# A change to a kernel

A Trainium2 kernel in raw Bass. Each change is traced through the code before it is run; then its result is given, and at the end why.

## The inputs

From the reference program:

~~~python
D_MODEL = 1024
BATCH = 1
SEQ = 256
DEPTH = 1
CHUNK = 64
N_META = 16
Q_BLOCK = 128
SB_HEADS = 8
SB_HEAD_DIM = 64
SB_WIDTH = SB_HEADS * SB_HEAD_DIM
MLA_HEADS = 8
MLA_Q_LORA = 384
MLA_KV_LORA = 256
MLA_NOPE = 64
MLA_ROPE = 32
MLA_V = 64
MLA_WIDTH = MLA_HEADS * MLA_V
ROPE_THETA = 10000.0
N_BRANCH = 2
IN_COLS = 3 * SB_WIDTH + MLA_Q_LORA + MLA_KV_LORA + MLA_ROPE + N_BRANCH * D_MODEL
D_FF = 2816
EPS = 1e-6
NEG_INF = -1e30
PAD_CHUNK_ID = 2 ** 30
N_HEADS = 8
HEAD_DIM = 64
ATTN_WIDTH = N_HEADS * HEAD_DIM
CONV_WIDTH = D_MODEL // 2
CONV_KERNEL = 31
N_EXPERTS = 32
TOP_K = 4
D_EXPERT = D_MODEL
SWIGLU_LIMIT = 7.0
SWIGLU_ALPHA = 1.702
MOE_BLOCK = 128
RMS_EPS = 1e-5
LN_EPS = 1e-5
N_MOD = 6
COL_SIZES = (CONV_WIDTH, CONV_WIDTH,
             ATTN_WIDTH, ATTN_WIDTH, ATTN_WIDTH,
             N_HEADS,
             D_MODEL, D_MODEL)
IN_COLS_2 = sum(COL_SIZES)
_drawn_inputs = setup_inputs
def setup_inputs(seed=0):
    out = dict(first_inputs(seed))
    for name, value in second_inputs(seed + 1).items():
        if name != "x":
            out[name + "_2"] = value
    return out
def setup_inputs(seed=0):
    import zlib
    import numpy as np
    out = dict(_drawn_inputs(seed))
    spreads = {}
    factors = {'ffn1_pre_g': 3.162,
     'ffn1_post_g': 4.167,
     'mix_pre_g': 2.759,
     'b_gate': 7.509,
     'q_norm_g': 8.0,
     'kv_norm_g': 8.0,
     'mix_post_g': 3.677,
     'ffn2_pre_g': 5.335,
     'ffn2_post_g': 7.506,
     'b_ada_2': 3.853,
     'norm1_g_2': 8.0,
     'conv_b_2': 55.12,
     'conv_ln_g_2': 38.978,
     'conv_ln_b_2': 64.0,
     'norm2_g_2': 3.195,
     'b_router_2': 29.313,
     'b_exp_in_2': 23.69,
     'b_exp_out_2': 64.0}
    for name, (base, spread) in spreads.items():
        noise = np.random.default_rng([zlib.crc32(name.encode()), seed]).standard_normal(out[name].shape)
        drawn = base * np.exp(spread * noise) if base else spread * noise
        out[name] = __import__('jax').numpy.asarray(drawn.astype(out[name].dtype))
    for name, factor in factors.items():
        out[name] = (out[name] * factor).astype(out[name].dtype)
    return out
~~~

## The kernel

This version passes the check below. Parts that the changes do not touch are left out, as marked.

~~~python
import concourse.bass as bass
from concourse import mybir
from concourse.alu_op_type import AluOpType as ALU
from contextlib import ExitStack
import numpy as np
P = 128
D = 1024
KD = D // P
SEQ = 256
META = 16
TOK = SEQ + META
FF = 2816
NF = FF // P
HEADS = 8
# ... lines 15 to 26 left out
BLK = 16
# ... lines 28 to 86 left out
CONST = {}
# ... lines 88 to 92 left out
        CONST[name] = (at, n)
        at += n
    return at
NCONST = _const_columns()
# ... lines 97 to 120 left out
    put("cos", np.tile(np.concatenate([np.cos(ang), np.cos(ang)]), (4, 1)))
    put("sin", np.tile(np.concatenate([-np.sin(ang), np.sin(ang)]), (4, 1)))
# ... lines 123 to 130 left out
def build(nc, xT_in, stream, ada, c_in, cols_in, const_in, w_exp_in, w_exp_out, b_exp, out):
# ... lines 132 to 138 left out
    with ctx:
        def sb(name, shape, dt=f32):
            return ctx.enter_context(nc.sbuf_tensor(name, shape, dt))
        def sem(name):
            return ctx.enter_context(nc.semaphore(name))
# ... lines 144 to 167 left out
        cst = sb("cst", [P, NCONST])
# ... lines 169 to 175 left out
        bank = [ctx.enter_context(nc.psum_tensor(f"bank{i}", [P, 512], f32)) for i in range(8)]
        def const(name, lo=0, hi=None, rows=P):
            at, n = CONST[name]
            return cst[0:rows, at + lo:at + (n if hi is None else hi)]
        def vec(name, i=0, n=1, rows=P):
            at, _ = COLS[name]
            return col[0:rows, at + i:at + i + n]
# ... lines 183 to 232 left out
        lat = a.take(7, TOK)
# ... lines 234 to 237 left out
        lat_sq = arena[:, a.at:a.at + 5 * TOK].rearrange("p (a b) -> p a b", a=5)
        graw = a.take(16, SEQ)
        uq = a.take(8, SEQ)
        kn = a.take(4, TOK)
        v2 = a.take(3, 512)
        t_e = a.take(2, 640)
# ... lines 244 to 251 stand in the diff
        y_area_at = ring_at + (SLOTS - 1) * PIECE * 4
        y_hi, y_lo = [at_place(f"y_sb_{n}", [P, 4, SEQ], f32r, over=y_area_at + i * 4096)[0]
                      for i, n in enumerate(("hi", "lo"))]
        sb_at = arena_at + 7 * TOK * 4
        yy_hi, yy_lo = [at_place(f"y_mla_{n}", [P, 4, SEQ], f32r, over=sb_at + i * 4096)[0]
                        for i, n in enumerate(("hi", "lo"))]
# ... lines 258 to 271 left out
        lfn = a.take(2, HEADS)
# ... lines 273 to 288 left out
        dead = CONST["cap"][0]
        y2 = cst[:, dead:dead + 4 * SEQ].rearrange("p (a b) -> p a b", a=4)
        assert dead + 4 * SEQ <= CONST["sel"][0]
# ... lines 292 to 296 left out
        S = a.take(2, SLOT_TOK)
# ... lines 298 to 307 left out
        gl, gs, hm = (cst[:, dead + 512 * i:dead + 512 * i + 512] for i in range(3))
# ... lines 309 to 344 left out
        dve_chain = sem("dve_chain")
# ... lines 346 to 364 left out
        AT = {
# ... lines 366 to 372 left out
            proj: bases(("lat", 7), ("qk", 8), ("v", 1), ("uq", 8), ("ukv", 5), ("gates", 16), ("o1", 8),
# ... lines 374 to 385 left out
        hid_split = sem("hid_split")
        w_high = sem("w_high")
        w_split = sem("w_split_pool")
        w_lower = sem("w_lower_dve")
        down_ready = sem("down_ready")
        down_out = sem("down_out")
# ... lines 392 to 397 stand in the diff
        la_ready = sem("la_ready")
        cap_done = sem("cap_done")
        at_done = sem("at_done")
        av_done = sem("av_done")
        y_out = sem("y_out")
        y_part = {n: sem(f"y_lower_{n}") for n in ("sb", "mla")}
        soft = {k: {n: sem(f"{n}_{k}") for n in ("scores", "maxed", "exped", "normed", "pt", "pt_v", "pt_a",
# ... lines 405 to 411 stand in the diff
        conv_out = sem("conv_out")
        logf_ready = sem("logf_ready")
        logf_t = sem("logf_t")
        logf_n = sem("logf_n")
        f_sums = sem("f_sums")
        f_out = sem("f_out")
# ... lines 418 to 456 left out
        def real(x):
            return x[:, META:TOK]
        block = ctx.enter_context(nc.Block())
        @block.sync
        def _(sp):
# ... lines 462 to 469 left out
            for p in range(DENSE):
# ... lines 471 to 478 left out
                if p == 3:
                    sp.dma_start(cst[:, NFIRST:], const_in[:, NFIRST:]).then_inc(const_rest, 16)
# ... lines 481 to 536 left out
        def _(pe):
# ... lines 538 to 558 left out
            def ffn(f, at, lo):
                w = TOK - lo
                base = f * NF
                def first_tiles():
# ... lines 563 to 565 left out
                    for k in range(KD):
                        pe.wait_ge(x_split, AT[x_split]["f2_pre"] + k + 1)
                        for j in range(2):
                            for g in range(2):
                                c0 = (g * KD + k) * P
# ... lines 571 to 577 left out
                def up_tile(j, piece, hid_at, first=False):
                    pe.wait_ge(w_lower, piece)
                    pe.wait_ge(hid_ready, hid_at)
                    for g in range(2):
                        for k in range(KD):
                            c0 = (g * KD + k) * P
# ... lines 584 to 601 left out
                for m in range(KD):
                    pe.wait_ge(down_out, f * KD + m + 1)
                    for k in range(NF):
                        p, c0 = at_block // BLK, at_block % BLK * P
# ... lines 606 to 695 left out
            for i in range(4, 7):
                pe.wait_ge(evac["lat"], (i - 3) if i < 6 else 5)
                tile(cur, bank[i % 2][:, 0:TOK], lambda k: split_x(k, 0, TOK), KD, proj)
            for i in range(8):
                if i >= 2:
                    pe.wait_ge(evac["qk"], i - 1)
                lo = META if i < 4 else 0
                tile(cur, bank[2 + i % 2][:, 0:TOK - lo], lambda k: split_x(k, lo, TOK), KD, proj)
            pe.wait_ge(evac["lat"], 7)
            v_parts = ((META, P), (META + P, P), (0, META))
            natural(cur, KD, [(bank[4 + t][0:n, :], lambda k, c0=c0, n=n: split_x(k, c0, c0 + n))
                              for t, (c0, n) in enumerate(v_parts)], proj)
# ... lines 708 to 714 left out
            for i in range(8):
                if i >= 2:
                    pe.wait_ge(evac["uq"], i - 1)
                tile(cur, bank[2 + i % 2][:, 0:SEQ], lambda k: lat[:, k, META:TOK], 3, proj)
            pe.wait_ge(n_out, AT[n_out]["ckv"] + 2)
            for i in range(4):
                if i >= 2:
                    pe.wait_ge(evac["ukv"], i - 1)
                tile(cur, bank[i % 2][:, 0:TOK], lambda k: lat[:, 3 + k, :], 2, proj)
            pe.wait_ge(evac["v"], 3)
            natural(cur, 2, [(bank[4 + t][0:n, :], lambda k, c0=c0, n=n: lat[:, 3 + k, c0:c0 + n])
                             for t, (c0, n) in enumerate(v_parts)], proj)
            pe.wait_ge(evac["uq"], 8)
            pe.wait_ge(evac["ukv"], 7)
            def gate_tile(i, which):
                if i >= 2:
                    pe.wait_ge(evac[which], i - 1)
                tile(cur, bank[6 + i % 2][:, 0:SEQ], lambda k: split_x(k, META, TOK) if which == "gates"
                     else split_x(k, 0, SEQ), KD, proj)
            def gate_half(i, part):
                if part == 0 and i >= 2:
                    pe.wait_ge(evac["gates"], i - 1)
                for k in range(part * KD // 2, (part + 1) * KD // 2):
                    _, parts, back = cur.take()
                    begin, last = three(bank[6 + i % 2][:, 0:SEQ], *parts, *split_x(k, META, TOK), k == 0, k == KD - 1)
# ... lines 740 to 744 left out
            def rows(x, j, n=64):
                return x[64 * j:64 * j + n]
            def z(h):
# ... lines 748 to 752 left out
                kk, qq = rows(sb_k[:, m, :], j), rows(sb_q[:, m, :], j)
                mm(X[:, 0:256], kk[:, META:META + P], qq, start=True, stop=False, tile_position=pos,
                   skip_group_check=True)
                mm(X[:, 256:384], kk[:, META + P:TOK], qq[:, P:SEQ], start=False, stop=False, tile_position=pos,
                   skip_group_check=True)
                mm(Y[0:META, 0:256], kk[:, 0:META], qq, start=True, stop=False, tile_position=pos,
                   skip_group_check=True).then_inc(z_ready, 1)
            def suffix(h):
                pe.wait_ge(sp_done, h + 1)
                X, Y, sp_ = bank[h % 2], bank[2 + h % 2], t_sp[:, h % 2, :]
                tri, no = const("neg_tri_ge"), const("neg_ones")
                kw = dict(start=False, skip_group_check=True)
# ... lines 765 to 767 left out
                mm(Y[0:META, 0:256], no[:, 0:META], sp_[:, 0:256], stop=False, **kw)
                mm(Y[0:META, 128:256], no[:, 0:META], sp_[:, 256:384], stop=False, **kw)
                mm(Y[0:META, 0:256], const("neg_tri_ge", 0, META, META), sp_[0:META, 384:640], stop=True,
                   **kw).then_inc(la_ready, 1)
            def pv(h, v, ready, parts):
# ... lines 773 to 775 left out
                for n, (vt, n_rows, ap, lo) in enumerate(parts):
                    last = mm(o[:, lo:SEQ], v[0:n_rows, vt, 64 * h:64 * h + 64], ap,
                              start=(n == 0), stop=(n == len(parts) - 1), tile_position=pos,
                              skip_group_check=True)
                last.then_inc(ready, 1)
            def av(h):
# ... lines 782 to 785 left out
                pv(h, sb_v, av_done,
                   ((0, P, t[:, 0:256], 0), (1, P, t[:, 256:384], P), (2, META, t[0:META, 384:640], 0)))
            gi = 0
            z(0)
            for h in range(HEADS):
                gate_half(gi, 0)
                if h + 1 < HEADS:
# ... lines 793 to 795 left out
                gi += 1
                if h:
                    av(h - 1)
            av(HEADS - 1)
            def scores_mla(h):
                m, j = h // 2, h % 2
                if h >= 2:
# ... lines 803 to 818 stand in the diff
                pe.wait_ge(s["normed"], h + 1)
                if h:
                    pe.wait_ge(s["pt_v"], h)
                    if kind == "mla":
                        pe.wait_ge(s["pt_a"], h)
                for o, i in parts:
                    last = nc.tensor.transpose(o, i, const("ident"))
                last.then_inc(s["pt"], 1)
            def pt_mla(h):
                p = p_sb[:, h % 2, :]
                b2, b3 = bank[2], bank[3]
                transposes("mla", h, p, ((b3[0:META, 0:P], p[:, 0:META]), (b2[:, 0:P], p[:, META:144]),
                                         (b3[0:META, P:256], p[:, 144:160]), (b2[:, P:256], p[:, 160:288]),
                                         (b2[:, 256:384], p[:, 288:416])))
            def pv_mla(h):
# ... lines 834 to 841 left out
                pv(h, v2, s["pv"],
                   ((0, P, t[:, 0:256], 0), (1, P, t[:, 256:384], P), (2, META, t[0:META, 384:640], 0)))
            scores_mla(0)
            for h in range(HEADS):
                gate_half(gi, 0)
                if h + 1 < HEADS:
# ... lines 848 to 853 left out
            pv_mla(HEADS - 1)
# ... lines 855 to 875 left out
            ffn(1, FFN2_AT, META)
# ... lines 877 to 888 left out
            for k in range(KD):
                last = mm(bank[6][0:HEADS, 0:SEQ], vec("w_f", k * HEADS, HEADS), x_mix2[:, k, :],
                          start=(k == 0), stop=(k == KD - 1))
            last.then_inc(proj, 1)
            kw = dict(skip_group_check=True)
# ... lines 894 to 915 left out
            def scores_fa(h):
# ... lines 917 to 919 left out
                Bk = bank[h % 2]
                q_, k_ = rows(q2[:, m, :], j), rows(k2[:, m, :], j)
                for t, (c0, n) in enumerate(((0, P), (P, SEQ))):
                    mm(Bk[:, c0:c0 + n], q_[:, t * P:t * P + P], k_[:, 0:n], start=True, stop=False,
                       tile_position=(64 * j, 0), skip_group_check=True)
                    mm(Bk[:, c0:c0 + n], const("sel", h * P, h * P + P, HEADS), neg_f[0:8, 0:n],
                       start=False, stop=False, skip_group_check=True)
                    last = mm(Bk[:, c0 + n - P:c0 + n], ident_b[:, :], causal_b[:, :],
                              start=False, stop=True, skip_group_check=True)
# ... lines 929 to 1023 left out
            def first(e, ks):
                for k in ks:
                    pe.wait_ge(in_place, e * SLOTS + (k + 1))
                    for gu in range(2):
                        for j, pos, pr in halves:
                            c0 = gu * D + j * 512
# ... lines 1030 to 1072 left out
            with pe.Fori(0, n_blocks) as g:
                e = pe.value_load(block_i[0:1, bass.ds(g, 1)], min_val=0, max_val=E - 1)
                pe.wait_ge(m_oh1, g + 1)
                for gu in range(2):
                    for j, pos, pr in halves:
                        c0 = gu * D + j * 512
# ... lines 1079 to 1106 left out
                for k in range(KD):
# ... lines 1108 to 1110 left out
                    for j, pos, pr in halves:
                        c0 = (k % 2) * D + j * 512
# ... lines 1113 to 1124 left out
        def _(act):
            A = nc.scalar.activation
            act.dma_start(cst[:, 0:NFIRST], const_in[:, 0:NFIRST]).then_inc(const_sem, 16)
# ... lines 1128 to 1140 left out
            def squares(n, tiles, src, after=None, first=0):
                for m in range(tiles):
# ... lines 1143 to 1152 left out
            def split_piece(p, it=None):
# ... lines 1154 to 1157 left out
                A(w_hi[:, BUF[p], :], ring[:, p % RING, :], ACT.Copy).then_inc(w_high, 1)
            def split_input(n, x, width, lo=0):
                for m in range(KD):
                    act.wait_ge(n_out, AT[n_out][n] + m + 1)
                    A(x_hi[:, m, lo:lo + width], x[:, m, 0:width], ACT.Copy).then_inc(x_high, 1)
# ... lines 1163 to 1170 left out
            def ffn(f, at, w):
# ... lines 1172 to 1187 left out
                for i in range(NF, FFN_PIECES):
                    split_piece(at + i + 2)
                    while m < KD and (m + 1) * NF <= (i - NF + 1) * BLK:
# ... lines 1191 to 1193 left out
                        A(nrm[:, m, 0:w], b, ACT.Copy).then_inc(down_out, 1)
# ... lines 1195 to 1215 left out
            for i in range(7):
                two_ahead(i, MIX1_AT, MIX1_AT + MIX1_PROJ - 1)
                act.wait_ge(proj, AT[proj]["lat"] + i + 1)
                A(lat[:, i, :], bank[i if i < 4 else i % 2][:, 0:TOK], ACT.Copy).then_inc(evac["lat"], 1)
            act.wait_ge(evac["lat"], 5)
            for i in range(8):
                two_ahead(7 + i, MIX1_AT, MIX1_AT + MIX1_PROJ - 1)
                act.wait_ge(proj, AT[proj]["qk"] + i + 1)
                if i < 4:
                    A(sb_q[:, i, :], bank[2 + i % 2][:, 0:SEQ], ACT.Copy, scale=0.125).then_inc(evac["qk"], 1)
                else:
                    A(sb_k[:, i - 4, :], bank[2 + i % 2][:, 0:TOK], ACT.Copy).then_inc(evac["qk"], 1)
                if i == 2:
                    for m in range(5):
                        lo = META if m < 3 else 0
                        A(lat_sq[:, m, 0:TOK - lo], lat[:, m, lo:TOK], ACT.Square).then_inc(n_sq, 1)
# ... lines 1232 to 1235 left out
            act.wait_ge(proj, AT[proj]["v"] + 1)
            for t, n in enumerate((P, P, META)):
                A(sb_v[0:n, t, :], bank[4 + t][0:n, :], ACT.Copy).then_inc(evac["v"], 1)
            for i in range(8):
                act.wait_ge(proj, AT[proj]["uq"] + i + 1)
                A(uq[:, i, :], bank[2 + i % 2][:, 0:SEQ], ACT.Copy).then_inc(evac["uq"], 1)
# ... lines 1242 to 1248 stand in the diff
            def gate_evac(i, which):
                act.wait_ge(proj, AT[proj][which] + i + 1)
                if which == "gates":
                    A(graw[:, i, :], bank[6 + i % 2][:, 0:SEQ], ACT.Identity,
                      bias=vec("b_gate", i)).then_inc(evac[which], 1)
                else:
                    A(graw2[:, i, :], bank[6 + i % 2][:, 0:SEQ], ACT.Copy).then_inc(evac[which], 1)
            def open_gates(which, gr, tiles=range(KD)):
                use(ACT.Sigmoid)
                act.wait_ge(evac[which], 16)
                for m in tiles:
                    A(gr[:, m, :], gr[:, m, :], ACT.Sigmoid)
                    A(gr[:, 8 + m, :], gr[:, 8 + m, :], ACT.Sigmoid).then_inc(gates_ready, 1)
            def softplus_part(h):
# ... lines 1263 to 1265 left out
                link(A(e_[0:META, 384:640], Y[0:META, 0:256], ACT.Abs))
                for func, kw in ((ACT.Exp, dict(scale=-1.0)), (ACT.Ln, dict(bias=const("one")))):
                    A(e_[:, 0:384], e_[:, 0:384], func, **kw)
                    kw = dict(kw, bias=const("one", rows=META)) if "bias" in kw else kw
                    last = A(e_[0:META, 384:640], e_[0:META, 384:640], func, **kw)
# ... lines 1271 to 1273 left out
            def attend_exp(h):
# ... lines 1275 to 1280 left out
                A(t[0:META, 384:640], Y[0:META, 0:256], ACT.Exp)
                A(t[:, 0:128], e_[:, 0:128], ACT.Exp)
                A(t[:, 256:384], e_[:, 256:384], ACT.Exp).then_inc(at_done, 1)
            def y_evac(h, dst, ready, done, upper=None):
                if h >= 0 and h % 2:
                    act.wait_ge(ready, h + 1)
                    m = h // 2
                    last = A(dst[:, m, :], bank[4 + m % 2][:, 0:SEQ], ACT.Copy)
                    if upper is not None:
                        last = A(upper[:, 4 + m, :], bank[4 + m % 2][:, 0:SEQ], ACT.Copy)
# ... lines 1291 to 1295 left out
            for h in range(HEADS):
                if h + 1 < HEADS:
# ... lines 1298 to 1302 left out
            y_evac(HEADS - 1, y_hi, av_done, y_out)
# ... lines 1304 to 1311 left out
            for h in range(HEADS):
                if h + 1 < HEADS:
# ... lines 1314 to 1319 left out
                A(pt_sb[0:META, h % 2, 384:640], bank[3][0:META, 0:256], ACT.Copy)\
                    .then_inc(soft["mla"]["pt_a"], 1)
                y_evac(h - 1, yy_hi, soft["mla"]["pv"], soft["mla"]["y"])
            y_evac(HEADS - 1, yy_hi, soft["mla"]["pv"], soft["mla"]["y"])
# ... lines 1324 to 1326 left out
            for m in range(KD):
# ... lines 1328 to 1330 left out
                A(x_hi[:, m, 0:SEQ], x_out1[:, m, :], ACT.Copy).then_inc(x_high, 1)
            for m in range(KD):
# ... lines 1333 to 1340 left out
                A(mix_o[:, m, :], b, ACT.Copy).then_inc(evac["w1"], 1)
# ... lines 1342 to 1344 left out
            split_input("f2_pre", x_all, SEQ, META)
# ... lines 1346 to 1367 left out
            link(A(lf[0:8, :], bank[6][0:8, 0:SEQ], ACT.Identity, bias=vec("b_forget", rows=8)))
            link(A(lft[0:8, :], lf[0:8, :], ACT.Abs))
            link(A(lft[0:8, :], lft[0:8, :], ACT.Exp, scale=-1.0))
            A(lft[0:8, :], lft[0:8, :], ACT.Ln, bias=const("one", rows=8)).then_inc(evac["f"], 1)
            for i in range(8):
                two_ahead(i, MIX2_AT + CT, DENSE)
                if i == 4:
                    act.wait_ge(logf_t, 1)
                    A(lfn[:, :, :].rearrange("p a b -> p (a b)"), bank[2][:, 0:16], ACT.Copy).then_inc(logf_n, 1)
                act.wait_ge(proj, AT[proj]["qk2"] + i + 1)
                b = bank[4 + i % 2][:, 0:SEQ]
                if i < 4:
                    A(q2[:, i, :], b, ACT.Copy, scale=0.125).then_inc(evac["qk2"], 1)
                else:
                    A(k2[:, i - 4, :], b, ACT.Copy).then_inc(evac["qk2"], 1)
            act.wait_ge(f_sums, 1)
            A(neg_f[0:8, :], bank[2][0:8, 256:512], ACT.Copy, scale=-1.0).then_inc(f_out, 1)
# ... lines 1385 to 1387 left out
            for t in range(2):
                A(w2v[:, t, :], bank[t][:, :], ACT.Copy).then_inc(evac["v2"], 1)
            def exp_fa(h):
# ... lines 1391 to 1393 left out
                b_, i = bank[h % 2], h % 2
                A(p2[:, i, 0:P], b_[:, 0:P], ACT.Exp, bias=smx[:, i, 0:1], accum_out=ssum[:, i, 0:1])
                A(p2[:, i, P:384], b_[:, P:384], ACT.Exp, bias=smx[:, i, 1:2],
                  accum_out=ssum[:, i, 1:2]).then_inc(soft["fa"]["exped"], 1)
            def high_conv():
                for m in range(CT):
                    act.wait_ge(conv_out, m + 1)
                    A(o_hi[:, m, :], cv[:, m, :], ACT.Copy).then_inc(o_high, 1)
            exp_fa(0)
            for h in range(HEADS):
                if h + 1 < HEADS:
# ... lines 1405 to 1418 left out
                if h == HEADS - 1:
# ... lines 1420 to 1424 left out
                A(pt2[:, h % 2, :], bank[2][:, 0:384], ACT.Copy).then_inc(soft["fa"]["pt_v"], 1)
                y_evac(h - 1, y2, soft["fa"]["pv"], soft["fa"]["y"], o_hi)
            y_evac(HEADS - 1, y2, soft["fa"]["pv"], soft["fa"]["y"], o_hi)
            at_piece = MIX2_AT + CT + 6 + HEADS
# ... lines 1429 to 1432 left out
            for m in range(KD):
# ... lines 1434 to 1436 left out
                A(x_hi[:, m, 0:SEQ], x_out2[:, m, :], ACT.Copy).then_inc(x_high, 1)
# ... lines 1438 to 1445 left out
            for t in range(2):
                for c in range(2):
                    A(h2n[:, t, c * 512:c * 512 + 512], bank[2 + 2 * t + c][:, :], ACT.Copy)\
# ... lines 1449 to 1454 left out
            A(xg, bank[7][:, :], ACT.Copy).then_inc(m_xg, 1)
            act.wait_ge(m_xt, 1)
            A(xT[:, :, :, :].rearrange("p a b c -> p (a b c)"), bank[1][:, :], ACT.Copy).then_inc(m_xts, 1)
# ... lines 1458 to 1460 left out
            with act.Fori(0, n_blocks) as g:
# ... lines 1462 to 1465 left out
                A(xg, bank[0][:, :], ACT.Copy).then_inc(m_xg, 1)
                act.wait_ge(m_hmt, g + 1)
                A(hmT[:, :, :, :].rearrange("p a b c -> p (a b c)"), bank[4][:, :], ACT.Copy, scale=1 / 1.702)\
# ... lines 1469 to 1471 left out
                A(ST[:, :, :].rearrange("p a b -> p (a b)"), bank[0][:, 0:256], ACT.Copy).then_inc(m_sts, 1)
                act.wait_ge(m_y, g + 1)
                A(ye, bank[5][:, :], ACT.Copy).then_inc(m_ys, 1)
            use("natural_log_exp_and_others")
            for n, m in enumerate(FIN_ORDER):
                act.wait_ge(fin_x, n + 1)
                A(sq[:, n, 0:SEQ], fin[:, m, :], ACT.Square).then_inc(n_sq, 1)
            root("final", SEQ, D, "eps2")
# ... lines 1480 to 1485 stand in the diff
                    nc.gpsimd.tensor_tensor(w_lo[:, BUF[p], c:c + REST_COLS], ring[:, p % RING, c:c + REST_COLS],
                                            w_hi[:, BUF[p], c:c + REST_COLS].bitcast(f32),
                                            ALU.subtract).then_inc(w_split, 1)
            for j in range(SLOTS):
                pool.wait_ge(slot_in[j], loaded[j] + 16)
                pool.sem_inc(in_place, 1)
# ... lines 1492 to 1507 left out
        def _(dve):
            V = nc.vector
# ... lines 1510 to 1514 left out
            def mark(ins):
                seen[0] += 1
                ins.then_inc(dve_chain, 1)
            def settle():
                dve.wait_ge(dve_chain, seen[0])
# ... lines 1520 to 1525 left out
            tt = V.tensor_tensor
# ... lines 1527 to 1531 left out
            def rest(p):
                dve.wait_ge(w_high, ORDER[p] + 1)
                tt(w_lo[:, BUF[p], :], ring[:, p % RING, :], w_hi[:, BUF[p], :].bitcast(f32), ALU.subtract)\
# ... lines 1535 to 1538 left out
            def normed(n, tiles, src, gain, dst, then=lambda m: None):
                dve.wait_ge(n_rs, AT[n_rs][n] + 1)
                for m in range(tiles):
# ... lines 1542 to 1545 left out
                then(tiles - 1)
            def residual(n, src, gain, into, upd):
                dve.wait_ge(n_rs, AT[n_rs][n] + 1)
                at = seen[0]
                def add(m):
                    dve.wait_ge(dve_chain, at + m + 1)
                    tt(into(m), into(m), src(m), ALU.add).then_inc(upd, 1)
                for m in range(KD):
                    s = src(m)
                    mark(stt(s, s, gain(m), rstd[:, 0:s.shape[1]], ALU.mult, ALU.mult))
                    if m:
                        add(m - 1)
                add(KD - 1)
            def lower(n, x, width, lo=0):
                def of(m):
                    dve.wait_ge(x_high, AT[x_split][n] + m + 1)
                    tt(x_lo[:, m, lo:lo + width], x[:, m, 0:width], x_hi[:, m, lo:lo + width].bitcast(f32),
                       ALU.subtract).then_inc(x_split, 1)
                return of
            def add_squares(n, m, width, squares=sq):
# ... lines 1566 to 1571 left out
                last = tt(s, s, squares[:, m - 1, 0:width], ALU.add)
# ... lines 1573 to 1583 left out
            def ada_tile(n):
# ... lines 1585 to 1587 left out
                V.tensor_tensor_reduce(out=ada_t, in0=ada_w[:, n % 2, :], in1=c_all, scale=1.0, scalar=0.0,
                                       op0=ALU.mult, op1=ALU.add,
                                       accum_out=mod[:, n:n + 1]).then_inc(ada_used, 1)
            def ffn(f, at, w):
                base = f * NF
                def hidden(j):
# ... lines 1594 to 1596 left out
                    tt(hid[:, 0:w], sig[:, i, 0:w], bank[2 * i + 1][:, 0:w], ALU.mult).then_inc(hid_ready, 1)
# ... lines 1598 to 1601 left out
                    tt(lo, hid[:, 0:w], hi.bitcast(f32), ALU.subtract).then_inc(hid_split, 1)
# ... lines 1603 to 1621 left out
            def split_bias(n):
                three, mid, low = slice(0, 3 * E), slice(E, 2 * E), slice(2 * E, 3 * E)
# ... lines 1624 to 1626 left out
                if n == 1:
                    link(tt(b_raw[three, :], b_raw[three, :], bias[three, :], ALU.subtract))
                if n in (2, 3):
                    rows = mid if n == 2 else low
                    link(V.tensor_copy(bias[rows, :], b_raw[rows, :]))
                if n == 4:
                    link(tt(b_raw[low, :], b_raw[low, :], bias[low, :], ALU.subtract))
# ... lines 1634 to 1643 left out
            rest(MIX1_GATES[0])
            normed("cq", 3, lambda m: lat[:, m, META:TOK], lambda m: vec("q_g", m), lambda m: lat[:, m, META:TOK])
            normed("ckv", 2, lambda m: lat[:, 3 + m, :], lambda m: vec("kv_g", m), lambda m: lat[:, 3 + m, :])
            rest(MIX1_GATES[1])
            dve.wait_ge(const_rest, 16)
            mark(tt(lat[:, 5, :], lat[:, 5, :], const("cos"), ALU.mult))
            mark(tt(lat[:, 6, :], lat[:, 6, :], const("sin"), ALU.mult))
# ... lines 1651 to 1661 stand in the diff
                tt(lo[:, m, :], bank[4 + m % 2][:, 0:SEQ], hi[:, m, :].bitcast(f32), ALU.subtract)\
                    .then_inc(y_part[n], 1)
            def softplus(h):
                dve.wait_ge(e_done, h + 1)
                X, Y = bank[h % 2], bank[2 + h % 2]
                e_, s = t_e[:, h % 2, :], t_sp[:, h % 2, :]
                mark(stt(s[:, 0:384], X[:, 0:384], 0.0, e_[:, 0:384], ALU.max, ALU.add))
                mark(stt(s[0:META, 384:640], Y[0:META, 0:256], 0.0, e_[0:META, 384:640], ALU.max, ALU.add))
                settle()
                tt(s[:, 0:128], s[:, 0:128], const("strict"), ALU.mult)
                tt(s[:, 256:384], s[:, 256:384], const("strict"), ALU.mult).then_inc(sp_done, 1)
            def cap_diagonal(h):
                dve.wait_ge(la_ready, h + 1)
                X, e_ = bank[h % 2], t_e[:, h % 2, :]
                tt(e_[:, 0:128], X[:, 0:128], const("cap"), ALU.min)
                tt(e_[:, 256:384], X[:, 256:384], const("cap"), ALU.min).then_inc(cap_done, 1)
            softplus(0)
            for h in range(HEADS):
                if h + 1 < HEADS:
# ... lines 1681 to 1694 left out
            def soft_max(kind, h, p, split):
# ... lines 1696 to 1698 left out
                settle()
                ts(smx[:, i, :], smx[:, i, :], -1.0, None, ALU.mult).then_inc(soft[kind]["maxed"], 1)
            def mla_scores(h):
# ... lines 1702 to 1704 left out
                link(stt(p_sb[:, h % 2, :], bank[h % 2][:, 0:416], MLA_SCALE, const("mla_mask"),
                         ALU.mult, ALU.add))
                soft_max("mla", h, p_sb, 144)
            dve.wait_ge(av_done, HEADS)
            mla_scores(0)
            for h in range(HEADS):
                soft_norm("mla", h, p_sb, 144)
                if h + 1 < HEADS:
# ... lines 1713 to 1723 left out
            def gated(n, gr, tmp, to, then=lambda m: None):
                for m in range(KD):
# ... lines 1726 to 1730 left out
                    mark(tt(tmp[:, 0, :], bank[b0][:, 0:SEQ], gr[:, m, :], ALU.mult))
                    mark(tt(tmp[:, 1, :], bank[b0 + 1][:, 0:SEQ], gr[:, 8 + m, :], ALU.mult))
                    settle()
                    tt(to[:, m, 0:SEQ], tmp[:, 0, :], tmp[:, 1, :], ALU.add).then_inc(evac[n], 1)
# ... lines 1735 to 1743 left out
            for p, tiles in ((MIX1_OUT[5], (1,)), (MIX1_OUT[6], (2,)), (MIX1_OUT[7], (3,)), (FFN2_AT, (4, 5)),
                             (FFN2_AT + 1, (6,))):
                rest(p)
                for m in tiles:
# ... lines 1748 to 1751 left out
            normed("f2_pre", KD, lambda m: real(res[:, m, :]), lambda m: vec("f2_pre", m),
                   lambda m: x_all[:, m, 0:SEQ], lower("f2_pre", x_all, SEQ, META))
# ... lines 1754 to 1756 left out
            link(tt(mod, mod, vec("b_ada", 0, 48), ALU.add))
            link(ts(g1s, mod[:, 8:16], 1.0, None, ALU.add))
            link(ts(g2s, mod[:, 32:40], 1.0, None, ALU.add))
            mark(tt(g1s, g1s, vec("n1_g", 0, 8), ALU.mult))
            mark(tt(g2s, g2s, vec("n2_g", 0, 8), ALU.mult))
# ... lines 1762 to 1767 left out
            def shifted_lower(m):
                dve.wait_ge(x_high, AT[x_split]["n1"] + m + 1)
                stt(x_lo[:, m, 0:SEQ], x_mix2[:, m, :], mod[:, m:m + 1], x_hi[:, m, 0:SEQ].bitcast(f32),
                    ALU.add, ALU.subtract).then_inc(x_split, 1)
# ... lines 1772 to 1782 left out
            def conv_taps(n):
                for _ in range(n):
# ... lines 1785 to 1793 left out
                    else:
# ... lines 1795 to 1797 left out
                        else:
                            stt(cv[:, m, :], x, w, conv_acc[m], ALU.mult, ALU.add).then_inc(conv_done, 1)
                    tap_end[m] = seen[0]
            conv_taps(EARLY_TAPS)
            def fa_max(h):
                dve.wait_ge(soft["fa"]["scores"], h + 1)
                b_, i = bank[h % 2], h % 2
                V.reduce_max(smx[:, i, 0:1], b_[:, 0:P], AX.X, negate=True).then_inc(soft["fa"]["maxed"], 1)
                V.reduce_max(smx[:, i, 1:2], b_[:, P:384], AX.X, negate=True).then_inc(soft["fa"]["maxed"], 1)
            def centre_conv():
                dve.wait_ge(conv_done, CT)
                dve.wait_ge(n_sum, AT[n_sum]["ln_mean"] + 1)
                for m in range(CT):
                    stt(cv[:, m, :], bank[3][:, 0:SEQ], -1.0 / 512, cv[:, m, :], ALU.mult, ALU.add)                        .then_inc(ln_in, 1)
            def scale_conv():
# ... lines 1813 to 1817 left out
                for m in range(CT):
                    dve.wait_ge(dve_chain, at + m + 1)
                    ts(cv[:, m, :], cv[:, m, :], vec("ln_g", m), vec("ln_b", m), ALU.mult, ALU.add)                        .then_inc(n_out, 1)
            def silu_conv():
                for m in range(CT):
                    dve.wait_ge(ln_sigmoid, m + 1)
                    tt(cv[:, m, :], cv[:, m, :], conv_s[:, m, :], ALU.mult).then_inc(conv_out, 1)
                for m in range(CT):
                    dve.wait_ge(o_high, m + 1)
                    tt(o_lo[:, m, :], cv[:, m, :], o_hi[:, m, :].bitcast(f32), ALU.subtract).then_inc(conv_split, 1)
            def lower_y(m):
                dve.wait_ge(soft["fa"]["y"], m + 1)
                tt(o_lo[:, 4 + m, :], y2[:, m, :], o_hi[:, 4 + m, :].bitcast(f32), ALU.subtract).then_inc(o_split, 1)
# ... lines 1831 to 1915 left out
            settle()
# ... lines 1917 to 1921 left out
            def where(g):
                at_ = dve.value_load(block_i[0:1, bass.ds(g, 1)], min_val=0, max_val=E - 1)
                e_ = dve.value_load(order_i[0:1, bass.ds(at_, 1)], min_val=0, max_val=E - 1)
                b_ = dve.value_load(block_i[0:1, bass.ds(g + width, 1)], min_val=0, max_val=3)
                return e_, b_
            def slots(b_):
                return cst[:, bass.ds(b_ * SLOT_TOK + CONST["iota"][0], SLOT_TOK)]
            def select(e_, b_):
                for t in range(2):
                    last = V.tensor_scalar(S[:, t, :], slots(b_), slot[:, t, bass.ds(e_, 1)], None, ALU.is_equal)
                return last
            def one_hot(to, e_):
                return V.tensor_scalar(to[0:3 * E, :], const("ones", 0, SLOT_TOK, 3 * E),
                                       cst[0:3 * E, bass.ds(e_ + CONST["eye3"][0], 1)], None, ALU.mult)
            def add_up(r, banks=(6, 7)):
                for j in range(2):
                    a_ = acc[:, 4 * j + 2 * r:4 * j + 2 * r + 2, :]
                    last = tt(a_, a_, bank[banks[j]][:, :].rearrange("p (a b) -> p a b", a=2), ALU.add)
# ... lines 1940 to 1946 left out
            settle()
# ... lines 1948 to 1952 left out
            settle()
# ... lines 1954 to 1959 left out
            with dve.Fori(0, n_blocks) as g:
# ... lines 1961 to 1977 left out
                stt(hm, ul, 1.0, gs, ALU.add, ALU.mult).then_inc(m_hm, 1)
# ... lines 1979 to 1983 left out
            for r in range(2):
# ... lines 1985 to 1988 left out
                for m in FIN_ORDER[4 * r:4 * r + 4]:
                    stt(fin[:, m, :], acc[:, m, :], mod[:, 40 + m:41 + m], real(res[:, m, :]),
                        ALU.mult, ALU.add).then_inc(fin_x, 1)
# ... lines 1992 to 1996 left out
def block_stream(mats):
    parts = []
    for w, kind in mats:
        k, n = w.shape
        if kind == "tiles":
            parts.append(w.reshape(k // P, P, n // P, P).transpose(1, 2, 0, 3).reshape(P, -1))
        else:
            parts.append(w.reshape(k // P, P, n).transpose(1, 0, 2).reshape(P, -1))
    s = np.concatenate(parts, axis=1)
    return s.reshape(P, -1, PIECE).transpose(1, 0, 2)
def interleave(a, b):
    k = a.shape[0]
    return np.stack([a.reshape(k, -1, P), b.reshape(k, -1, P)], axis=2).reshape(k, -1)
def column(v):
    return np.asarray(v).reshape(-1, P).T
def kernel(**inputs):
# ... lines 2013 to 2016 left out
    at = np.cumsum([0, 512, 512, 512, 384, 256, 32, 2048])
    sq_, sk_, sv_, cq_, ckv_, kr_, gt_ = [w_in[:, at[i]:at[i + 1]] for i in range(7)]
    def swap(w):
        return np.concatenate([w[..., 16:], w[..., :16]], axis=-1)
    uq = x["w_uq"][0]
    ukv = x["w_ukv"][0]
# ... lines 2023 to 2030 stand in the diff
    at = np.cumsum([0, 512, 512, 512, 512, 512, 8, 1024, 1024])
    val, gat, q2, k2, v2, wf, gc, ga = [w2[:, at[i]:at[i + 1]] for i in range(8)]
    mix2 = block_stream([
        (np.concatenate([interleave(val, gat), q2, k2], axis=1), "tiles"), (v2, "rows"),
        (np.concatenate([gc, ga], axis=1), "tiles"),
        (interleave(x["w_conv_out_2"][0], x["w_attn_out_2"][0]), "tiles"), (x["w_out_2"][0], "tiles")])
    def ffn(n):
        return block_stream([(interleave(x[f"{n}_w_gate"][0], x[f"{n}_w_up"][0]), "tiles"),
                             (x[f"{n}_w_down"][0], "tiles")])
    stream = np.ascontiguousarray(np.concatenate([ffn("ffn1"), mix1, ffn("ffn2"), mix2]))
    cols = {
# ... lines 2042 to 2047 left out
        "conv_w": x["conv_w_2"][0].reshape(CONV_K, CT, P).transpose(2, 1, 0).reshape(P, -1),
        "w_f": wf.reshape(KD, P, HEADS).transpose(1, 0, 2).reshape(P, -1),
        "w_router": x["w_router_2"][0].reshape(KD, P, E).transpose(1, 0, 2).reshape(P, -1),
        "b_router": np.tile(x["b_router_2"], (P, 1)),
        "b_forget": np.concatenate([x["b_forget_2"][0], np.zeros(P - HEADS, np.float32)])[:, None],
    }
    arrays = {
        "xT_in": np.ascontiguousarray(np.concatenate([x["meta_tokens"], x["x"][0]]).T),
        "stream": stream,
        "ada": np.ascontiguousarray(x["w_ada_2"][0].T.reshape(48, P, D)),
        "c_in": np.ascontiguousarray(x["c_2"][0]),
        "cols_in": np.ascontiguousarray(np.concatenate([cols[k] for k in COLS], axis=1)),
        "const_in": shape_constants(),
        "w_exp_in": np.ascontiguousarray(
            x["w_exp_in_2"][0].reshape(E, 4, 2, P, 2 * D).transpose(0, 1, 3, 2, 4)).reshape(E * 4, P, 4 * D),
        "w_exp_out": np.ascontiguousarray(
            x["w_exp_out_2"][0].reshape(E, 2, 4, P, D).transpose(0, 1, 3, 2, 4)).reshape(E * 2, P, 4 * D),
        "b_exp": np.ascontiguousarray(np.concatenate([x["b_exp_in_2"][0], x["b_exp_out_2"][0]], axis=1)),
# ... lines 2066 to 2073 left out
~~~

## The check

Each version is built for the chip and then run in the instruction-level simulator with its race detector on. The run must end, and the outputs must be finite and agree with the reference within bounds. A version can fail by a data race, a semaphore race, a deadlock, NaN or inf, wrong values, a read of memory that it has not written, or a refusal by the build. The simulator fills memory that was never written with NaN and refuses most reads of bytes that still belong to an earlier tile. The race detector takes semaphore waits and drains, with what follows from them, as order. Queue order serves between TensorE's matmuls and transposes, except in the row-tile case below; on another engine it does not order a compute instruction's write after an earlier compute instruction's read, whatever the distance. It also counts as data races, when nothing orders them, two engines on one PSUM bank and 32-partition quadrant, reads included; two matmuls from different row tiles of one tiling mode into one bank and quadrant; and two Pool instructions in which different Q7 cores both read or both write the same 16 partitions, the cores being counted from each operand's start partition. A wait on an engine's compute instruction covers its earlier compute instructions. Most reads of SBUF or PSUM bytes last written under another tensor's name are refused, padding included.

## Change 1, to the kernel above

~~~diff
--- before.py
+++ after.py
@@ -244,8 +244,10 @@
         t_sp = a.take(2, 640)
         spare = ring[:, RING + SPLIT_BUFS - 1, :]
         t_a = spare[:, 0:1280].rearrange("p (a b) -> p a b", a=2)
-        qr = uq[:, 4:6, :]
         kr = lat[:, 5, :]
+        k_odd = [lat[:, i, :] for i in (0, 1, 2, 6)]
+        uq_pair = uq.rearrange("p (a b) n -> p a b n", b=2)
+        turned = t_sp[:, :, :].rearrange("p a b -> p (a b)")[:, 0:4 * SEQ].rearrange("p (a b) -> p a b", a=4)
         a2 = Area(arena, a.at - 2560)
         p_sb = a2.take(2, 416)
         pt_sb = a2.take(2, 640)
@@ -392,6 +394,7 @@
         evac = {n: sem(f"evac_{n}") for n in ("lat", "qk", "v", "uq", "ukv", "gates", "o1", "w1",
                                               "conv", "qk2", "v2", "f", "gates2", "o2", "w2")}
         roped = sem("roped")
+        k_whole = sem("k_whole")
         z_ready = sem("z_ready")
         e_done = sem("e_done")
         sp_done = sem("sp_done")
@@ -405,7 +408,6 @@
                                                  "pv", "y")} for k in ("mla", "fa")}
         gates_ready = sem("gates_ready")
         conv_sig = sem("conv_sig")
-        conv_in = sem("conv_in")
         conv_done = sem("conv_done")
         ln_in = sem("ln_in")
         ln_sigmoid = sem("ln_sigmoid")
@@ -803,16 +805,13 @@
                     pe.wait_ge(soft["mla"]["maxed"], h - 1)
                 if h == 0:
                     pe.wait_ge(at_done, HEADS)
-                    pe.wait_ge(roped, 2)
+                    pe.wait_ge(roped, 3)
+                    pe.wait_ge(k_whole, 1)
                 Bk = bank[h % 2]
-                r, g = h // 4, 32 * (h % 4)
-                qn_, kn_ = rows(uq[:, m, :], j), rows(kn[:, m, :], j)
-                qr_, kr_ = qr[g:g + 32, r, :], kr[g:g + 32, :]
+                k_ = k_odd[m] if j else kn[:, m, :]
                 for t, (c0, n) in enumerate(((0, 144), (144, TOK))):
-                    mm(Bk[:, c0:c0 + n], qn_[:, t * P:t * P + P], kn_[:, 0:n], start=True, stop=False,
-                       tile_position=(64 * j, 0), skip_group_check=True)
-                    last = mm(Bk[:, c0:c0 + n], qr_[:, t * P:t * P + P], kr_[:, 0:n], start=False, stop=True,
-                              tile_position=(g, 0), skip_group_check=True)
+                    last = mm(Bk[:, c0:c0 + n], uq[:, h, t * P:t * P + P], k_[:, 0:n], start=True, stop=True,
+                              skip_group_check=True)
                 last.then_inc(soft["mla"]["scores"], 1)
             def transposes(kind, h, p, parts):
                 s = soft[kind]
@@ -1242,7 +1241,10 @@
             split_piece(MIX1_GATES[1])
             for i in range(4):
                 act.wait_ge(proj, AT[proj]["ukv"] + i + 1)
-                A(kn[:, i, :], bank[i % 2][:, 0:TOK], ACT.Copy).then_inc(evac["ukv"], 1)
+                if i == 3:
+                    act.wait_ge(roped, 1)
+                A(kn[0:64, i, :], bank[i % 2][0:64, 0:TOK], ACT.Copy)
+                A(k_odd[i][64:P, :], bank[i % 2][64:P, 0:TOK], ACT.Copy).then_inc(evac["ukv"], 1)
             act.wait_ge(proj, AT[proj]["ukv"] + 5)
             for t, n in enumerate((P, P, META)):
                 A(v2[0:n, t, :], bank[4 + t][0:n, :], ACT.Copy).then_inc(evac["ukv"], 1)
@@ -1480,6 +1482,14 @@
         @block.gpsimd
         def _(pool):
             loaded = [16 * ROUNDS if s < RING else 0 for s in range(SLOTS)]
+            pool.wait_ge(evac["uq"], 8)
+            nc.gpsimd.memset(kn[96:P, :, :], 0.0)
+            nc.gpsimd.memset(lat[0:32, 0:3, :], 0.0)
+            pool.wait_ge(roped, 1)
+            nc.gpsimd.memset(lat[0:32, 6, :], 0.0)
+            nc.gpsimd.tensor_copy(kn[64:96, :, :], kr[64:96, :].unsqueeze(1).to_broadcast([32, 4, TOK]))
+            nc.gpsimd.tensor_copy(lat[32:64, 0:3, :], kr[32:64, :].unsqueeze(1).to_broadcast([32, 3, TOK]))
+            nc.gpsimd.tensor_copy(lat[32:64, 6, :], kr[32:64, :]).then_inc(k_whole, 1)
             for p in POOL_PIECES:
                 pool.wait_ge(w_high, ORDER[p] + 1)
                 for c in range(0, PIECE, REST_COLS):
@@ -1651,11 +1661,15 @@
             settle()
             tt(lat[:, 5, :], lat[:, 5, :], lat[:, 6, :], ALU.add).then_inc(roped, 1)
             dve.wait_ge(evac["uq"], 8)
-            for m in range(2):
-                mark(tt(uq[:, 4 + m, :], uq[:, 4 + m, :], const("cos", META), ALU.mult))
-                mark(tt(uq[:, 6 + m, :], uq[:, 6 + m, :], const("sin", META), ALU.mult))
-            settle()
-            tt(uq[:, 4:6, :], uq[:, 4:6, :], uq[:, 6:8, :], ALU.add).then_inc(roped, 1)
+            for b_, rope, swapped in ((0, 64, 96), (1, 32, 0)):
+                on, off = slice(rope, rope + 32), slice(swapped, swapped + 32)
+                trig = [cst[r, CONST[n][0] + META:CONST[n][0] + TOK].unsqueeze(1).to_broadcast([32, 4, SEQ])
+                        for n, r in (("cos", on), ("sin", off))]
+                mark(tt(turned[on, :, :], uq_pair[off, :, b_, :], trig[1], ALU.mult))
+                mark(tt(uq_pair[on, :, b_, :], uq_pair[on, :, b_, :], trig[0], ALU.mult))
+                settle()
+                tt(uq_pair[on, :, b_, :], uq_pair[on, :, b_, :], turned[on, :, :], ALU.add).then_inc(roped, 1)
+            dve.wait_ge(roped, 3)
             def lower_y1(n, m):
                 hi, lo, done = (y_hi, y_lo, y_out) if n == "sb" else (yy_hi, yy_lo, soft["mla"]["y"])
                 dve.wait_ge(done, m + 1)
@@ -2023,8 +2037,9 @@
     krs = np.tile(kr_, (1, 4)), np.tile(swap(kr_), (1, 4))
     mix1 = block_stream([
         (np.concatenate([cq_, ckv_, krs[0], krs[1], sq_, sk_], axis=1), "tiles"), (sv_, "rows"),
-        (np.concatenate([uq[..., :64].reshape(384, 512), uq[..., 64:].reshape(384, 256),
-                         swap(uq[..., 64:]).reshape(384, 256)], axis=1), "tiles"),
+        (np.concatenate([a[:, h] for h in range(HEADS) for a in
+                         ((uq[..., :64], uq[..., 64:], swap(uq[..., 64:])) if h % 2 == 0 else
+                          (swap(uq[..., 64:]), uq[..., 64:], uq[..., :64]))], axis=1), "tiles"),
         (ukv[..., :64].reshape(256, 512), "tiles"), (ukv[..., 64:].reshape(256, 512), "rows"),
         (gt_, "tiles"), (interleave(x["w_sb_o"][0], x["w_mla_o"][0]), "tiles"), (x["w_out"][0], "tiles")])
     w2 = x["w_in_2"][0]
~~~

### Trace

1. Hunks in order.
 - Views: `qr` goes. `k_odd` names lat tiles 0, 1, 2, 6, `uq_pair` views uq as 4×2 tiles, and `turned` views the first 1024 floats of t_sp.
 - Semaphores: `k_whole` is added and `conv_in` removed.
 - PE: `scores_mla` does one 128-row matmul per query tile into `bank[h % 2]`, with waits on roped 3 and k_whole 1.
 - ACT: the ukv evacuation is split over kn[0:64] and k_odd[64:128].
 - Pool: three memsets and three copies go in ahead of the POOL_PIECES loop.
 - DVE: the rope of q is rewritten, with two roped increments and a wait.
 - Host: the w_uq columns are reordered by head.

2. Host layout. Each head now has 64 + 32 + 32 = 128 columns, so 8 heads make 1024 columns, the same 8 uq tiles as before. For h = 0 the tile rows are nope 0–63, rope 64–95, swapped 96–127. For h = 1 they are swapped 0–31, rope 32–63, nope 64–127. The ukv columns are untouched: tile m holds head 2m in rows 0–63 and head 2m+1 in rows 64–127.

3. Do the key rows match? For even heads kn[:, m] has nope in 0–63 from ACT, kr in 64–95 from the Pool copy and zeros in 96–127. For odd heads k_odd[m] has zeros in 0–31, kr in 32–63 and nope in 64–127. kr carries four copies of the 32 rope rows (`np.tile(kr_, (1, 4))`), and cos and sin are tiled by 4, so any 32-row group is right. The leftover swapped q rows meet zeros and are finite projections, so they add nothing. For h = 7, m = 3, k_odd[3] is lat tile 6: ACT fills 64–127, Pool fills 0–31 by memset and 32–63 by copy. Every row of all eight operands has a writer.

4. Rope arithmetic. For b_ = 0, turned[64:96] = uq[96:128]·sin[96:128], uq[64:96] is scaled by cos[64:96], and the sum goes back to uq[64:96]. For b_ = 1 the rows are 32–63 and 0–31. sin already carries its signs. Are the two SBUF inputs in one quadrant each time? 96/96, 64/64, 64/64; then 0/0, 32/32, 32/32. The Trainium skill's Vector page ties the hang to inputs in different quadrants, so no instruction here is of that kind. The product goes to another quadrant as output; in that page's rule an output's quadrant bears only on whether an instruction is held.

5. DVE order. The two products are marked and `settle()` precedes the add. The second round touches other partitions of turned and uq than the first add. Could softplus(0) overwrite `turned` while the last add reads it? t_sp[:, 0] covers the first 640 floats, so the bytes do overlap; `dve.wait_ge(roped, 3)` closes that. The count is 1 for lat plus 2 for the loop, all from DVE, so each threshold is met by one set of increments.

6. Old readers of lat tiles 0–2. The uq matmuls read `lat[:, k, META:TOK]`. Pool's memset follows `evac["uq"]` 8, which needs PE to have finished uq. ACT's write of k_odd[i] follows `AT[proj]["ukv"] + i + 1`, later in PE's in-order stream. The ckv and v matmuls read tiles 3 and 4 only, which are not overwritten. DVE's norm of cq stands before the uq matmuls.

7. Tile 6. DVE reads it in `tt(lat[:, 5, :], lat[:, 5, :], lat[:, 6, :], ALU.add)`, which raises roped to 1. ACT at i = 3 waits for roped 1, and so does Pool before its memset of tile 6. kr is copied after the same wait. Can ACT's wait lock? DVE before roped 1 needs `rest(MIX1_GATES[1])`, whose split_piece ACT issues just before the ukv loop. The const_rest DMA comes from SP at piece 3. No cycle shows.

8. ACT and Pool on the same tiles: kn rows 0–63 against 64–127, and lat rows 64–127 against 0–63, are disjoint. The single increment on the second ACT copy covers the first copy too, so `evac["ukv"]` still reaches 7: 4 plus 3. PE has waited for 7 before the gates, hence before scores_mla(0), and bank 0 or 1 is reused only after both halves are out.

9. Pool among itself. The six instructions write disjoint bytes: kn 96–127, lat 0–31, kn 64–95, lat 32–63. Their operands are 32 rows, so cores counted from the start partition are 0 and 1 each time, and the two reads of kr[32:64] use the same cores. The question is the following `tensor_tensor` on w_lo and ring over 128 rows: there, core 2 serves rows 32–47, which core 0 served in the copy, with no wait of Pool's own on k_whole between. The bytes are different tensors. The Trainium skill's GPSIMD page states the hazard for partitions of data that another core wrote in the preceding instruction; nothing written by the copies is read or rewritten by the pieces. If the detector counts partitions without regard to bytes, this place would be reported when nothing orders the two. A race is ordinarily over the same memory, so it stays the largest open risk rather than a finding.

10. Does the new wait on uq block Pool pieces needed earlier? POOL_PIECES stands in lines left out. The printed PE code waits on w_lower, the DVE count, in ffn, and the first gate pieces are done by DVE's rest. A pool piece needed before uq would hang, but no printed line shows one.

11. Scores matmul. uq[:, h, t·128 : +128] is a 128×128 stationary operand. The moving operands are 144 and 272 columns, into columns 0–143 and 144–415 of one bank. Each output is a single matmul with start and stop, so the second start clears bits that nothing needs any more. No row tiles remain in this function. The order q by roped 3, k by k_whole and ukv 7 is complete for h = 0, and later heads follow in queue order.

12. Lifetime. lat 0–2 and 6 and all of uq must now live through head 7. y_mla starts at arena_at + 7·TOK·4, exactly past lat if lat opens the arena. p_sb and pt_sb start at a.at − 2560, which is t_e and t_sp, 2·640 each, so kn and uq are clear. PE has waited for at_done 8 before the MLA scores. No printed writer reaches the extended tiles. lat_sq is 1360 floats, inside graw's 4096.

13. Space is unchanged, since only views are added, and one semaphore replaces another. Uses of conv_in do not show in the printed lines.

14. Weighing. Arithmetic, coverage, counts and orderings close. The riskiest new access is ACT and Pool writing lat tile 6 while DVE may still read it; `.then_inc(roped, 1)` with both waits closes it. The remaining doubts are the detector's treatment of Pool cores in step 9, which would come out as a race, and unseen POOL_PIECES. The forecast is a pass.

Verdict before the run: it passes the check (chance of passing: 66 in 100).

### Result

The version passed the check.

## Why change 1 passed

A near version failed with a data race:

~~~text
RaceCondition: Single-core race (core 0)
WRITE(arena_53) without proper synchronization with prior op READ(arena_53) which is DVE instruction #247, but this WRITE is only synchronized with DVE instructions through #246.
Prior Instruction I-8299 : DVE TensorTensor wait:S[dve_chain]>=21 out=[dt.float32@arena_53_set+550576:[[16896, 32], [512, 4], [1, 256]]] in=[dt.float32@arena_53_set+550576:[[16896, 32], [512, 4], [1, 256]], dt.float32@arena_53_set+556272:[[16896, 32], [1, 1024]]] op=AluOpType.add  update:S[roped]++1
[cut]
~~~

From that version to this one:

~~~diff
--- before.py
+++ after.py
@@ -1670,4 +1670,5 @@
                 settle()
                 tt(uq_pair[on, :, b_, :], uq_pair[on, :, b_, :], turned[on, :, :], ALU.add).then_inc(roped, 1)
+            dve.wait_ge(roped, 3)
             def lower_y1(n, m):
                 hi, lo, done = (y_hi, y_lo, y_out) if n == "sb" else (yy_hi, yy_lo, soft["mla"]["y"])
~~~

The tightest place is the scratch view `turned`, cut from `t_sp`. The last rope add reads it, and `softplus(0)` then writes in `t_sp[:, 0, :]`, the first 640 of those 1024 floats; on the rows 32–63 that this add reads, it writes the first 384. Both run on DVE, and the check's stated rule is that queue order there does not order a write after an earlier read. `softplus` waits on `e_done`, and no printed wait on that path covers the last add.

The near version differs only in lacking `dve.wait_ge(roped, 3)`. Its message names the add as the prior reader. Offset 550576 is 32·16896 + 9904, so it starts at partition 32, the `b_ = 1` round. The second input, 556272, is 32·16896 + 15600 and runs 1024 floats: `turned`. The add is DVE #247, and the write was ordered only through #246, likely the last marked product that `settle()` covers. The writing instruction is cut from the message; it is likely the first write in `softplus(0)`.

With the line, roped reaches 3 only after the lat add and both round adds, all on DVE, so later DVE writes follow the read. The first round's add is already covered by the second `settle()`, since a wait on an engine's compute instruction covers its earlier compute instructions.

On a chip. No chip run of this version is shown, and a pass in the simulator leaves that open.

The trace in hindsight. The forecast was right. Step 5 decided it: it asked whether `softplus(0)` could overwrite `turned`, saw the overlap in `t_sp[:, 0]` and closed it with `dve.wait_ge(roped, 3)`, the one line whose absence failed. Step 14 ranked lat tile 6 as the riskiest access, though the near run shows the scratch in `t_sp` was the place that broke. The pass shows that the Pool copies followed by the full-height pieces of step 9 were not reported, but does not settle how the detector counts Pool cores; it settles the doubt of step 10, since no hang came. Steps 10, 12 and 13 rested partly on left-out lines: POOL_PIECES, later arena writers and other uses of `conv_in`.

To carry over. When a change borrows a later step's buffer as scratch on the same Vector queue, check that a wait covers the last read of the scratch before the buffer's owner writes it, and not only the instructions that an earlier settle covered.
